# A change to a kernel

A Trainium2 kernel in raw Bass. Each change is traced through the code before it is run; then its result is given, and at the end why.

## The inputs

From the reference program:

~~~python
D_MODEL = 1024
BATCH = 1
SEQ = 512
DEPTH = 2
D_MIX = D_MODEL
GROUP = D_MIX // 4
HEAD_DIM = 64
N_HEADS = GROUP // HEAD_DIM
D_IN = 10 * GROUP
CONV_WIDTH = 31
RET_CHUNK = 128
RET_ROT_THETA = 10000.0
MOBA_BLOCK = 256
MOBA_TOPK = 3
MOBA_QCHUNK = 64
ROPE_THETA = 500000.0
ROT_DIM = HEAD_DIM // 4
POOL_WINDOWS = (2, 4, 8, 16)
POOL_GROUP = GROUP // len(POOL_WINDOWS)
D_FF = -(-8 * D_MODEL // (3 * 256)) * 256
NEG = -1e30
kernel_name = "hybrid_parallel_conv_ret_moba_pool"
_drawn_inputs = setup_inputs
def setup_inputs(seed: int = 0) -> dict:
    key = jax.random.key(seed)
    ks = jax.random.split(key, 24)
    f32 = jnp.float32
    nrm = lambda k, shp, sc: jax.random.normal(k, shp, f32) * sc
    L = DEPTH
    return {
        "x": nrm(ks[0], (BATCH, SEQ, D_MODEL), 1.0),
        "attn_pre_g": 1.0 + nrm(ks[1], (L, D_MODEL), 0.05),
        "w_in": nrm(ks[2], (L, D_MODEL, D_IN), D_MODEL ** -0.5),
        "conv_w": nrm(ks[3], (L, CONV_WIDTH, GROUP), CONV_WIDTH ** -0.5),
        "conv_b": nrm(ks[4], (L, GROUP), 0.02),
        "conv_ln_g": 1.0 + nrm(ks[5], (L, GROUP), 0.05),
        "conv_ln_b": nrm(ks[6], (L, GROUP), 0.02),
        "ret_gn_g": 1.0 + nrm(ks[7], (L, GROUP), 0.05),
        "ret_gn_b": nrm(ks[8], (L, GROUP), 0.02),
        "pool_w": nrm(ks[9], (L, len(POOL_WINDOWS), POOL_GROUP, POOL_GROUP), POOL_GROUP ** -0.5),
        "pool_b": nrm(ks[10], (L, GROUP), 0.02),
        "pool_scale": 1.0 + nrm(ks[11], (L, GROUP), 0.1),
        "w_out": nrm(ks[12], (L, D_MIX, D_MODEL), D_MIX ** -0.5),
        "attn_post_g": 1.0 + nrm(ks[13], (L, D_MODEL), 0.05),
        "ffn_pre_g": 1.0 + nrm(ks[14], (L, D_MODEL), 0.05),
        "w_gate": nrm(ks[15], (L, D_MODEL, D_FF), D_MODEL ** -0.5),
        "w_up": nrm(ks[16], (L, D_MODEL, D_FF), D_MODEL ** -0.5),
        "w_down": nrm(ks[17], (L, D_FF, D_MODEL), D_FF ** -0.5),
        "ffn_post_g": 1.0 + nrm(ks[18], (L, D_MODEL), 0.05),
    }
def setup_inputs(seed=0):
    import zlib
    import numpy as np
    out = dict(_drawn_inputs(seed))
    spreads = {}
    factors = {'conv_ln_b': 4.734, 'ret_gn_b': 5.349, 'pool_b': 2.938}
    for name, (base, spread) in spreads.items():
        noise = np.random.default_rng([zlib.crc32(name.encode()), seed]).standard_normal(out[name].shape)
        drawn = base * np.exp(spread * noise) if base else spread * noise
        out[name] = __import__('jax').numpy.asarray(drawn.astype(out[name].dtype))
    for name, factor in factors.items():
        out[name] = (out[name] * factor).astype(out[name].dtype)
    return out
~~~

## The kernel

This version passes the check below. Parts that the changes do not touch are left out, as marked.

~~~python
import math
from contextlib import ExitStack
import concourse.bass as bass
from concourse import mybir
F32 = mybir.dt.float32
F16 = mybir.dt.float16
BF16 = mybir.dt.bfloat16
I32 = mybir.dt.int32
ALU = mybir.AluOpType
ACT = mybir.ActivationFunctionType
AX_X = mybir.AxisListType.X
P = 128
DM = 1024
S = 512
L = 2
KT = DM // P
HALF = S // 2
NT = S // P
G = DM // 4
HD = 64
NH = G // HD
CW = 31
FF = 2816
FT = FF // P
WINDOWS = (2, 4, 8, 16)
SLOT = 2048
PARTS = 4
RAW = SLOT // PARTS
NRAW = 4
EARLY = 2 * PARTS
RING = 8
W_SCALE = 1024.0
A_SCALE = 32.0
UNSCALE = 1.0 / (W_SCALE * A_SCALE)
# ... lines 35 to 43 stand in the diff
GU0 = OUT0 + N_OUT
DN0 = GU0 + N_GU
SLOTS = DN0 + N_DN
GU_HEAD = 4
DN_TAIL = 4
HALVES = ((0, 1), (2, 3))
# ... lines 50 to 56 stand in the diff
UNITS += [(DN0, (t,)) for t in (2, 3, 0, 1)]
# ... lines 58 to 64 stand in the diff
HIDDEN_AT = {(f, t): i for i, (f, tiles) in enumerate(HIDDEN) for t in tiles}
PAIR = (0, 2, 6, 4)
assert len(UNIT_AT) == NT * SLOTS
TICK0 = []
# ... lines 69 to 103 stand in the diff
PAR_COLS = 0
for name, cols in (("cw", 2 * CW), ("cb", 2),
                   ("lng", 2), ("lnb", 2), ("gng", 2), ("gnb", 2), ("pb", 2), ("ps", 2)):
    PAR[name] = PAR_COLS
    PAR_COLS += cols
# ... lines 109 to 111 left out
             ("gng", "gng", 2, 1.0 / RS), ("pbs", "pb", 2, 1.0))
for name, _, cols, _ in PARX_FROM:
    PARX[name] = PARX_COLS
    PARX_COLS += cols
# ... lines 116 to 123 stand in the diff
def trunk_program(nc, x, weights, params, gains, pool_w, consts, out):
    with ExitStack() as ctx:
        def sb(name, shape, dt=F32):
            return ctx.enter_context(nc.sbuf_tensor(name, shape, dt))
        def sem(name):
            return ctx.enter_context(nc.semaphore(name))
        xs = sb("xs", [P, NT, DM])
        hT = sb("hT", [P, 2, KT, S], F16)
# ... lines 132 to 139 left out
        ring = sb("ring", [P, RING, 2, SLOT], F16)
        U = sb("U", [P, FT * S])
# ... lines 142 to 147 left out
        ps = ctx.enter_context(nc.psum_tensor("ps", [P, 8 * 512], F32))
        bank = [ps[:, 512 * i:512 * (i + 1)] for i in range(8)]
        def C(name):
            at = CST[name]
            nxt = min([v for v in CST.values() if v > at] + [CST_COLS])
            return cst[:, at:nxt]
        ident, tri = C("ident"), C("tri")
        ident16, neg16 = C("ident16").bitcast(BF16), C("neg16").bitcast(BF16)
        fT = U[:, :].bitcast(F16).rearrange("p (h f t) -> p h f t", h=2, f=FT)
        def carve(buf, sizes):
            at, got = 0, []
            for n in sizes:
# ... lines 160 to 178 stand in the diff
        pr = pr_w.rearrange("p (b t) -> p b t", b=2)
        pT = pT_w.rearrange("p (b j t) -> p b j t", b=2, j=NT)
        t2_w, t4_w, t8, pooled_w = carve(Z, [2 * (HALF + 14), 2 * (HALF + 12), HALF + 8, 2 * HALF])
# ... lines 182 to 199 left out
        def half(s):
            return slice(HALF * s, HALF * (s + 1))
        def span(tiles):
            return slice(P * tiles[0], P * (tiles[-1] + 1))
        def tok(t):
            return slice(P * t, P * (t + 1))
        def b256(b):
            return bank[b][:, :].rearrange("p (c t) -> p c t", c=2)
        def b128(b):
            return bank[b][:, :].rearrange("p (c t) -> p c t", c=4)
# ... lines 210 to 220 left out
        x_in = [sem(f"x_in{t}") for t in range(NT)]
        zeros_sb = sem("zeros_sb")
        hi_split = sem("hi_split")
        lo_split = sem("lo_split")
        unit_done = sem("unit_done")
        mqT_sb = sem("mqT_sb")
        dve_tick = sem("dve_tick")
# ... lines 228 to 232 left out
        hT_ps = sem("hT_ps")
        h_hi = sem("h_hi")
        h_lo = sem("h_lo")
# ... lines 236 to 242 stand in the diff
        retS_sb = sem("retS_sb")
        retO_ps = sem("retO_ps")
        retO_sb = sem("retO_sb")
# ... lines 246 to 265 left out
        pool_u = sem("pool_u")
        pool_sb = sem("pool_sb")
        poolY_ps = sem("poolY_ps")
# ... lines 269 to 278 stand in the diff
        mM = sem("mM")
        mP = sem("mP")
        mPT_ps = sem("mPT_ps")
# ... lines 282 to 296 left out
        def unit_no(l, slot, s):
            return l * NU + UNIT_AT[(slot, 2 * s + 1)] + 1
        def tile_no(l, slot, t):
            return l * NU + UNIT_AT[(slot, t)] + 1
# ... lines 301 to 304 left out
        def hs(l, s):
            return 2 * l + s + 1
        def ts(l, t):
            return NT * l + t + 1
        def ths(l, t, h):
            return NH * (NT * l + t) + h + 1
        def fno(l, f, t):
# ... lines 312 to 317 stand in the diff
                return b256(b)[:, 0, :], b256(b)[:, 1, :]
            b = 2 * (f % 2)
            return bank[b][:, :], bank[b + 1][:, :]
        def yno(kind, l, t):
            return NT * (2 * l + (kind == "fpost")) + t
        def xno(kind, l, t):
            return NT * (2 * l + (kind == "fpre")) + t
        def raw_part(i):
            return slice(RAW * i, RAW * (i + 1))
# ... lines 327 to 334 left out
        def _(sp):
            def gain_load(g, l):
                sp.dma_start(gbc[:, g % 2, :], gains[l, g, :, :]).then_inc(gain_in[g % 2], 16)
            sp.dma_start(xs[:, 0, :], x[tok(0), :]).then_inc(x_in[0], 16)
            gain_load(1, 0)
            sp.dma_start(ident, consts[:, 0:P]).then_inc(ident_in, 16)
            sp.dma_start(xs[:, 1, :], x[tok(1), :]).then_inc(x_in[1], 16)
            for n in range(PARTS * L * SLOTS):
# ... lines 343 to 345 left out
                dst, landed, _ = raw_home(n)
                if n >= PARTS + EARLY + NRAW:
                    sp.wait_ge(lo_split, n - NRAW + 1)
                elif n >= PARTS + EARLY:
                    sp.wait_ge(lo_split, n - EARLY - NRAW + 1)
                sp.dma_start(dst, weights[n, :, :]).then_inc(landed, 16)
                if n == 2 * PARTS - 1:
                    for t in range(2, NT):
                        sp.dma_start(xs[:, t, :], x[tok(t), :]).then_inc(x_in[t], 16)
                if n == 3 * PARTS - 1:
                    sp.dma_start(cst[:, P:], consts[:, P:]).then_inc(consts_in, 16)
                    sp.wait_ge(dve_tick, 1)
# ... lines 358 to 361 left out
                if at == PARTS * (GU0 + 3) - 1:
                    sp.wait_ge(mPT_ps, ths(l, NT - 1, NH - 1))
                    gain_load(0, l)
                    sp.wait_ge(mPV, ths(l, NT - 1, NH - 1))
                    gain_load(3, l)
                if at == PARTS * (GU0 + 20) - 1:
                    sp.wait_ge(x_upd, yno("post", l, NT - 1) + 1)
                    gain_load(2, l)
                    if l + 1 < L:
                        sp.wait_ge(xn_sb, xno("fpre", l, NT - 1) + 1)
                        gain_load(1, l + 1)
            for i in range(2 * NT):
                t, cols = i // 2, slice(512 * (i % 2), 512 * (i % 2 + 1))
                sp.wait_ge(out_ready, i + 1)
                sp.dma_start(out[tok(t), cols], xs[:, t, cols]).then_inc(stored, 16)
            sp.wait_ge(stored, 32 * NT)
        SCALED = L * (len(PARX_FROM) + 1)
        @block.gpsimd
        def _(pool):
# ... lines 381 to 386 left out
            for l in range(L):
                cw = par[:, l, PAR["cw"]:PAR["cw"] + 2 * CW]
                nc.gpsimd.tensor_scalar(cw, cw, 0.5 * UNSCALE, 1.0, ALU.mult, ALU.mult).then_inc(setup_done, 1)
# ... lines 390 to 395 left out
        def _(pe):
            mm = nc.tensor.matmul
            freed_by = [None] * 8
            def take(b, sem, value):
                if freed_by[b] is not None:
                    pe.wait_ge(*freed_by[b])
                freed_by[b] = (sem, value)
            def split3(dst, w, a, first, last, weights_still, **kw):
                for i, (pw, pa) in enumerate(((0, 0), (0, 1), (1, 0))):
                    st, mv_ = (w[pw], a[pa]) if weights_still else (a[pa], w[pw])
                    ins = mm(dst, st, mv_, start=first and i == 0, stop=last and i == 2, **kw)
# ... lines 407 to 425 stand in the diff
                    "p (k n) -> p k n", k=KT if wide else 2) for p in range(2)]
# ... lines 427 to 450 stand in the diff
                    for b in ([unit_bank(slot, s)] if len(tiles) == 2 else [2 * (f % 2), 2 * (f % 2) + 1]):
                        take(b, *last_read(l, slot, s))
                    for c in range(2):
                        for k in range(KT):
                            if c or k:
                                between(KT * c + k)
                            cols = slice(P * c, P * (c + 1))
                            last = split3(dst[c], [w[0][:, k, cols], w[1][:, k, cols]],
                                          [hT[:, 0, k, span(tiles)], hT[:, 1, k, span(tiles)]],
                                          k == 0, k == KT - 1, True)
                else:
# ... lines 462 to 469 left out
                    for i, (m, c) in enumerate([(i // 2, i % 2) if final else (i % 2, i // 2) for i in range(4)]):
# ... lines 471 to 475 left out
                        cols = slice(512 * m, 512 * (m + 1))
                        last = split3(bank[PAIR[t] + m][:, :], [w[0][:, c, cols], w[1][:, c, cols]],
                                      [src[:, 0, k, tok(t)], src[:, 1, k, tok(t)]], n == 0 and c == 0,
                                      c == 1 and n == (N_OUT if kind == "post" else N_DN) - 1, False)
                        if final and i == 1:
                            last.then_inc(dn_half, 1)
                last.then_inc(unit_done, 1)
            def h_T(kind, l, t):
                n = xno(kind, l, t)
                pe.wait_ge(xn_sb, n + 1)
                for b in (PAIR[t], PAIR[t] + 1):
                    take(b, h_lo, n + 1)
                for k in range(KT):
                    last = transpose(b128(PAIR[t] + k // 4)[:, k % 4, :], xn[t % 2][:, P * k:P * (k + 1)])
                last.then_inc(hT_ps, 1)
# ... lines 491 to 497 stand in the diff
                        last = transpose(b128(4)[:, 2 * q + c, :], qk[:, q, t % 2, P * c:P * (c + 1)])
                last.then_inc(retT_ps, 1)
            def ret_S(l, t):
                pe.wait_ge(retT_sb, ts(l, t))
                take(6, retS_sb, 2 * ts(l, t) - 1)
                take(4, retS_sb, 2 * ts(l, t))
                for h in range(NH):
                    r = rows_of(h)
                    last = mm(b128((6, 4)[h % 2])[:, h // 2, :], rT[r, 2 + h // 2, :], rT[r, h // 2, :],
                              start=True, stop=True)
# ... lines 508 to 514 stand in the diff
                o = bank[5][:, 0:NH * HD].rearrange("p (h e) -> p h e", h=NH)
                for c in range(2):
                    for h in (2 * c, 2 * c + 1):
                        last = mm(o[:, h, :], sm[:, h, :], rv[:, t, HD * h:HD * (h + 1)], start=h == 0,
                                  stop=t == 0 and h == NH - 1, skip_group_check=True)
                    if t:
                        last = mm(bank[5][:, P * c:P * (c + 1)], rT[:, c, :], state[:, c, :], start=False,
                                  stop=c == 1, skip_group_check=True)
                if t < NT - 1:
                    take(6, state_sb, (NT - 1) * l + t + 1)
                    for c in range(2):
                        pc = slice(P * c, P * (c + 1))
                        last = mm(b128(6)[:, c, :], qk[:, 1, t % 2, pc], rv[:, t, pc], start=True, stop=True)
                last.then_inc(retO_ps, 1)
            def to_channels(b, src, done):
                for c in range(2):
                    for t in range(2):
                        last = transpose(b256(b)[:, c, tok(t)], src[:, t, P * c:P * (c + 1)])
                last.then_inc(done, 1)
            def ret_Y(l, s):
# ... lines 535 to 537 left out
            def conv_T(l, s):
                pe.wait_ge(conv_sb, hs(l, s))
                take(5, convN_sb, 2 * hs(l, s))
                for t in range(2):
                    for c in range(2):
                        last = transpose(b256(5)[:, t, P * c:P * (c + 1)], cacc[:, c, tok(t)])
                last.then_inc(convT_ps, 1)
            def conv_Y(l, s):
# ... lines 546 to 548 left out
            def pool_Y(l, s):
                pe.wait_ge(pool_sb, hs(l, s))
                pe.wait_ge(maps_in, 16 * 4 * L)
                take(6, pool_y32, 2 * hs(l, s))
                for c in range(2):
# ... lines 554 to 560 stand in the diff
                        last = transpose(b128(4)[:, 2 * q + c, :], mqk[:, q, t % 2, P * c:P * (c + 1)])
                last.then_inc(mT_ps, 1)
            def moba_S(l, t, h0):
                if h0 == 0:
                    pe.wait_ge(consts_in, 16)
                    pe.wait_ge(mqT_sb, ts(l, t))
                    pe.wait_ge(mkT_sb, ts(l, t))
# ... lines 568 to 575 left out
            def moba_PT(l, t, h):
                pe.wait_ge(mP, ths(l, t, h))
                take(5, mPT_sb, ths(l, t, h))
                for j in range(t + 1):
                    last = transpose(b128(5)[:, j, :], pr[:, h % 2, tok(j)])
                last.then_inc(mPT_ps, 1)
# ... lines 582 to 588 stand in the diff
                              mv[:, j, HD * h:HD * (h + 1)], start=j == 0, stop=j == t)
                last.then_inc(mPV, 1)
            def moba_Y(l, s):
                pe.wait_ge(mO_sb, ts(l, 2 * s + 1))
                take(5, moba_y, hs(l, s))
                to_channels(5, mo, mY_ps)
            def moba_stage(l, s, k):
# ... lines 596 to 642 left out
        def _(act):
            A = nc.scalar.activation
            def copy(dst, src, scale=1.0):
                return A(dst, src, ACT.Copy, scale=scale)
# ... lines 647 to 682 left out
            def glu_tanh(l, s):
                act.wait_ge(unit_done, unit_no(l, CONV_G, s))
                th_free((hb_sb, hs(l, s)))
                A(th, b256(unit_bank(CONV_G, s)), ACT.Tanh, scale=0.5 * UNSCALE).then_inc(glu_th, 1)
            def rg_tanh(l, s):
                act.wait_ge(unit_done, unit_no(l, RG, s))
                th_free((ret_g, hs(l, s)))
                A(th, b256(unit_bank(RG, s)), ACT.Tanh, scale=0.5 * UNSCALE).then_inc(rg_th, 1)
            def affine(dst, src, scale, bias):
                return A(dst, src, ACT.Identity, scale=scale, bias=bias)
            def conv_scale(l, s):
# ... lines 694 to 696 left out
                for t in range(2):
                    affine(cn[:, t, :], b256(5)[:, t, :], rsy[:, 8 + t:9 + t], nmr[:, 8 + t:9 + t]).then_inc(convN_sb, 1)
# ... lines 699 to 703 left out
            def ret_affine(l, s):
# ... lines 705 to 707 left out
                for c in range(2):
                    affine(rz[:, c, :], b256(5)[:, c, :], px(l, "gng", c), par_col(l, "gnb", c)).then_inc(ret_z, 1)
# ... lines 710 to 725 left out
            def from_unit(l, slot, s, dst, done):
                act.wait_ge(unit_done, unit_no(l, slot, s))
                copy(dst, b256(unit_bank(slot, s)), UNSCALE).then_inc(done, 1)
            def ret_T_copy(l, t):
                act.wait_ge(retT_ps, ts(l, t))
                if l or t:
                    act.wait_ge(retO_ps, ts(l, t) - 1)
                copy(rT, b128(4)).then_inc(retT_sb, 1)
            def ret_O_copy(l, t):
                act.wait_ge(retO_ps, ts(l, t))
# ... lines 736 to 755 stand in the diff
                act.wait_ge(mM, i)
                if i > 2:
                    act.wait_ge(mPT_ps, i - 2)
                if ts(l, t) > 2:
                    act.wait_ge(mO_sb, ts(l, t) - 2)
# ... lines 761 to 764 left out
            def m_PT_copy(l, t, h):
# ... lines 766 to 769 left out
                copy(pT[:, h % 2, 0:t + 1, :], b128(5)[:, 0:t + 1, :]).then_inc(mPT_sb, 1)
            def m_stage(l, s, k):
                def th_of(g, i):
                    return 2 * s + g // 2, 2 * (g % 2) + i
                if 1 <= k <= 4:
                    m_PT_copy(l, *th_of(k - 1, 0))
                if k <= 3:
                    m_exp(l, *th_of(k, 0))
                    m_exp(l, *th_of(k, 1))
                if 1 <= k <= 4:
                    m_PT_copy(l, *th_of(k - 1, 1))
            def silu(l, f, tiles):
                n = fno(l, f, tiles[0])
                act.wait_ge(unit_done, tile_no(l, GU0 + f, tiles[0]))
                if n > 2:
                    act.wait_ge(f_sb, n - 2)
                A(sil[:, n % 2, 0:P * len(tiles)], gu_tiles(f, tiles)[0], ACT.Silu,
                  scale=UNSCALE).then_inc(sil_done, 1)
            def hidden_hi(l, f, tiles):
                n = fno(l, f, tiles[0])
                act.wait_ge(f_sb, n)
                copy(fT[:, 0, f, span(tiles)], fbuf[:, n % 2, 0:P * len(tiles)]).then_inc(f_hi, 1)
            def hidden_steps(l, i0, i1):
                for i in range(i0, i1):
                    f, tiles = HIDDEN[i]
# ... lines 795 to 799 left out
            def split_hi(*slots):
                for n in slots:
                    if n >= L * SLOTS:
                        continue
                    if n >= RING:
                        act.wait_ge(unit_done, slot_free(n - RING))
                    for part in range(PARTS):
# ... lines 807 to 809 left out
                        copy(ring[:, n % RING, 0, raw_part(part)], src, W_SCALE).then_inc(hi_split, 1)
# ... lines 811 to 818 left out
            for l in range(L):
                square_x("pre", l, 2)
                square_y("fpost", l - 1, 3)
                square_x("pre", l, 3)
# ... lines 823 to 844 stand in the diff
                m_stage(l, 0, 4)
                split_hi(z + 9)
                hi_of(b256(5), mY_ps, 4, l, 0, A_SCALE, moba_hi)
                m_T_copy(l, 3)
# ... lines 849 to 862 stand in the diff
                split_hi(z + 13)
                ret_O_copy(l, 1)
# ... lines 865 to 871 stand in the diff
                rg_tanh(l, 0)
                hi_of(b256(5), mY_ps, 4, l, 1, A_SCALE, moba_hi)
                ret_affine(l, 0)
# ... lines 875 to 920 left out
            for m in range(2):
                act.wait_ge(*((dn_half, 1) if m == 0 else (unit_done, tile_no(L - 1, SLOTS - 1, NT - 1))))
# ... lines 923 to 927 left out
        def _(dve):
            V = nc.vector
            ticks = [0]
            def tick(ins):
                ins.then_inc(dve_tick, 1)
                ticks[0] += 1
                return ticks[0]
# ... lines 935 to 968 left out
            def split_lo(*slots):
                for slot in slots:
                    if slot >= L * SLOTS:
                        continue
                    for part in range(PARTS):
                        split_lo_part(slot, part)
# ... lines 975 to 1059 left out
            def conv(l, s, n):
# ... lines 1061 to 1067 left out
                for i in range(taps_done[(l, s)], min(taps_done[(l, s)] + n, 2 * CW)):
# ... lines 1069 to 1073 left out
                    else:
                        after(tap_tick[c])
                        ins = V.scalar_tensor_tensor(out=cacc[:, c, :], in0=src, scalar=w,
                                                     in1=cacc[:, c, :], op0=ALU.mult, op1=ALU.add)
                    if i == 2 * CW - 1:
                        ins.then_inc(conv_sb, 1)
# ... lines 1080 to 1108 left out
            scratch_read = []
            def rotate(out_, u, cos, sin, n, w):
                ma = m1[:, 0:2 * n * w].rearrange("p (a h d) -> p a h d", a=n, h=2)
                mb = m2[:, 0:2 * n * w].rearrange("p (a h d) -> p a h d", a=n, h=2)
                for sem_, value in scratch_read:
                    dve.wait_ge(sem_, value)
                tick(V.tensor_tensor(ma, u, cos.unsqueeze(2).to_broadcast([P, n, 2, w]), ALU.mult))
                tick(V.scalar_tensor_tensor(out=mb[:, :, 0, :], in0=u[:, :, 1, :], scalar=-1.0, in1=sin,
                                            op0=ALU.mult, op1=ALU.mult))
# ... lines 1118 to 1151 stand in the diff
                    dve.wait_ge(retO_ps, ts(l, t) - 1)
                smv = sm.rearrange("p (c two) t -> p two c t", two=2)
                for e, b in ((0, 6), (1, 4)):
                    V.tensor_tensor(smv[:, e, :, :], b128(b)[:, 0:2, :],
                                    tri.unsqueeze(1).to_broadcast([P, 2, P]), ALU.mult).then_inc(retS_sb, 1)
            def ret_state(l, t):
                dve.wait_ge(retO_ps, ts(l, t))
                if t == 0:
                    after(zeroed[0])
                else:
                    dve.wait_ge(state_sb, (NT - 1) * l + t)
                for i in range(2):
                    r = slice(HD * i, HD * i + HD)
                    ins = V.tensor_tensor(state[r, :, r], state[r, :, r], b128(6)[r, 0:2, r], ALU.add)
                    if i == 0:
                        tick(ins)
                    else:
                        ins.then_inc(state_sb, 1)
            def ret_norm(l, s, fill=None):
                dve.wait_ge(retO_sb, ts(l, 2 * s + 1))
# ... lines 1172 to 1198 left out
            def pool_windows(l, s):
                dve.wait_ge(pool_u, hs(l, s))
# ... lines 1201 to 1262 left out
            def hidden_steps(l, i0, i1):
                for i in range(i0, i1):
                    f, tiles = HIDDEN[i]
# ... lines 1266 to 1271 left out
            def zero(l):
                dve.wait_ge(unit_done, unit_no(l, CONV_A, 0))
# ... lines 1274 to 1288 left out
            for l in range(L):
# ... lines 1290 to 1292 left out
                norm_x("pre", l, 3)
                split_lo(z + 4)
                h_lo_of("pre", l, 2)
# ... lines 1296 to 1301 stand in the diff
                split_lo(z + 7)
                conv(l, 0, 18)
                m_max(l, 0, 0)
# ... lines 1305 to 1311 stand in the diff
                m_max(l, 0, 3)
                conv(l, 0, 11)
                m_max(l, 1, 0)
# ... lines 1315 to 1318 left out
                m_max(l, 1, 2)
                conv(l, 0, 2)
                m_max(l, 1, 3)
# ... lines 1322 to 1328 stand in the diff
                conv(l, 0, 2 * CW)
                lo_of(b256(5), moba_hi, 4, l, 0, A_SCALE, moba_y)
# ... lines 1331 to 1337 stand in the diff
                conv(l, 1, 1)
                split_lo(z + 10)
                zero(l)
                ret_mask(l, 0)
                conv_out(l, 0)
                split_lo(z + 11)
                conv(l, 1, 2)
                ret_state(l, 0)
                conv(l, 1, 1)
                lo_of(ybuf, conv_hi, 0, l, 0, 0.5 * A_SCALE, conv_y)
                m_max(l, 3, 0)
                m_max(l, 3, 1)
                split_lo(z + 12)
                conv(l, 1, 2)
# ... lines 1352 to 1363 stand in the diff
                conv(l, 1, 3)
                pool_windows(l, 0)
                conv(l, 1, 9)
# ... lines 1367 to 1426 left out
def constants():
    import numpy as np
    c = np.zeros((P, CST_COLS), np.float32)
    def put(name, a):
        c[:, CST[name]:CST[name] + a.shape[1]] = a
# ... lines 1432 to 1437 left out
    put("neg16", as_bfloat16(np.where(i[None, :] > i[:, None], -1e30, 0.0)))
    pos = np.arange(S, dtype=np.float64)
    gamma = 1.0 - 2.0 ** (-5.0 - np.arange(NH))
    grow = gamma[None, :] ** (pos[:, None] + 1.0)
# ... lines 1442 to 1451 stand in the diff
    adj = np.ones((P, 2, 16))
    for g, w in enumerate(WINDOWS):
        rows = slice(HD * (g % 2), HD * (g % 2) + HD)
        adj[rows, g // 2, :] = w / np.minimum(np.arange(16) + 1.0, w)
    put("adj", adj.reshape(P, 32))
    return c
def kernel(x, attn_pre_g, w_in, conv_w, conv_b, conv_ln_g, conv_ln_b, ret_gn_g, ret_gn_b, pool_w, pool_b,
# ... lines 1459 to 1461 left out
    from concourse.bass_utils import run_bass_kernel_spmd
    w_in, w_out, w_gate, w_up, w_down = map(np.asarray, (w_in, w_out, w_gate, w_up, w_down))
    weights = np.empty((L, SLOTS, P, SLOT), np.float32)
# ... lines 1465 to 1470 stand in the diff
    gu = np.stack([w_gate.reshape(L, KT, P, FT, P), w_up.reshape(L, KT, P, FT, P)], axis=4)
    weights[:, GU0:DN0] = gu.transpose(0, 3, 2, 1, 4, 5).reshape(L, N_GU, P, SLOT)
    weights[:, DN0:] = w_down.reshape(L, N_DN, 2, P, DM).transpose(0, 1, 3, 2, 4).reshape(L, N_DN, P, SLOT)
    weights = np.ascontiguousarray(weights.reshape(L * SLOTS, P, PARTS, RAW).transpose(0, 2, 1, 3)).reshape(
# ... lines 1475 to 1493 left out
~~~

## The check

Each version is built for the chip and then run in the instruction-level simulator with its race detector on. The run must end, and the outputs must be finite and agree with the reference within bounds. A version can fail by a data race, a semaphore race, a deadlock, NaN or inf, wrong values, a read of memory that it has not written, or a refusal by the build. The simulator fills memory that was never written with NaN and refuses most reads of bytes that still belong to an earlier tile. The race detector takes semaphore waits and drains, with what follows from them, as order. Queue order serves between TensorE's matmuls and transposes, except in the row-tile case below; on another engine it does not order a compute instruction's write after an earlier compute instruction's read, whatever the distance. It also counts as data races, when nothing orders them, two engines on one PSUM bank and 32-partition quadrant, reads included; two matmuls from different row tiles of one tiling mode into one bank and quadrant; and two Pool instructions in which different Q7 cores both read or both write the same 16 partitions, the cores being counted from each operand's start partition. A wait on an engine's compute instruction covers its earlier compute instructions. Most reads of SBUF or PSUM bytes last written under another tensor's name are refused, padding included.

## Change 1, to the kernel above

~~~diff
--- before.py
+++ after.py
@@ -35,9 +35,9 @@
 RSQRT_MAGIC = float(0x5F3759DF)
 RS = -8192.0
 RN = -1024.0 / 27.0
-MQ, MK, CONV_A, CONV_G, MV, RQ, RK, RV, POOL, RG = range(10)
+MQ, MK, CONV_A, CONV_G, MV, RV, RQ, RK, POOL, RG = range(10)
 BLOCK_OF = {CONV_A: 0, CONV_G: 1, RQ: 2, RK: 3, RV: 4, POOL: 9, MQ: 6, MK: 7, MV: 8, RG: 5}
-TOKEN_MAJOR = (RQ, RK, RV, MQ, MK, MV)
+PAIRS = {MQ: MK, MV: RV, RQ: RK}
 IN_GROUPS = (range(0, 4), range(4, 8), range(8, 10))
 N_IN, N_OUT, N_GU, N_DN = 10, 4, FT, FT // 2
 OUT0 = N_IN
@@ -50,7 +50,12 @@
 TILES = (0, 1, 2, 3)
 UNITS = []
 for group in IN_GROUPS:
-    UNITS += [(c, HALVES[s]) for s in range(2) for c in group]
+    for tiles in HALVES:
+        for c in group:
+            if c in PAIRS:
+                UNITS += [(c, (t,)) for t in tiles]
+            elif c not in PAIRS.values():
+                UNITS.append((c, tiles))
 UNITS += [(OUT0 + c, (t,)) for t in TILES for c in range(N_OUT)]
 UNITS += [(GU0 + c, HALVES[s]) for s in range(2) for c in range(GU_HEAD)]
 UNITS += [(GU0 + c, TILES) for c in range(GU_HEAD, N_GU)]
@@ -58,7 +63,7 @@
 UNITS += [(DN0 + c, (t,)) for c in range(1, N_DN - DN_TAIL) for t in TILES]
 UNITS += [(DN0 + c, (t,)) for t in TILES for c in range(N_DN - DN_TAIL, N_DN)]
 NU = len(UNITS)
-UNIT_AT = {(slot, t): i for i, (slot, tiles) in enumerate(UNITS) for t in tiles}
+UNIT_AT = {(c, t): i for i, (slot, tiles) in enumerate(UNITS) for c in {slot, PAIRS.get(slot, slot)} for t in tiles}
 FIRST_OF = {slot: min(UNIT_AT[slot, t] for t in TILES) for slot in range(SLOTS)}
 LAST_OF = {slot: max(UNIT_AT[slot, t] for t in TILES) for slot in range(SLOTS)}
 HIDDEN = [(slot - GU0, tiles) for slot, tiles in UNITS if GU0 <= slot < DN0]
@@ -69,35 +74,35 @@
 TICKS = 0
 for slot, tiles in UNITS:
     TICK0.append(TICKS)
-    TICKS += 2 * KT if slot < OUT0 or GU0 <= slot < DN0 else 4
+    TICKS += KT if slot in PAIRS else 2 * KT if slot < OUT0 or GU0 <= slot < DN0 else 4
 OUT_TICK = TICK0[FIRST_OF[OUT0]]
 GU_TICK = TICK0[FIRST_OF[GU0]]
 DN_TICK = TICK0[UNIT_AT[DN0 + N_DN - DN_TAIL, 0]]
 AT = [
     {
-        ("pre_T", 2): 57, ("pre_T", 3): 58, ("moba_T", 0): 96, ("moba_T", 1): 107, ("moba_stage", 0): 124,
-        ("moba_stage", 1): 134, ("moba_T", 2): 150, ("moba_stage", 2): 158, ("moba_stage", 3): 164,
-        ("moba_stage", 4): 174, ("moba_stage", 5): 176, ("moba_Y", 0): 179, ("moba_T", 3): 180,
-        ("moba_stage", 6): 184, ("conv_T", 0): 186, ("moba_stage", 7): 208, ("ret_T", 0): 211,
-        ("conv_Y", 0): 211, ("ret_S", 0): 212, ("ret_O", 0): 217, ("ret_T", 1): 219, ("moba_stage", 8): 221,
-        ("ret_S", 1): 225, ("ret_O", 1): 229, ("moba_stage", 9): 258, ("ret_T", 2): 277,
-        ("moba_stage", 10): 280, ("ret_S", 2): 280, ("moba_stage", 11): 285, ("moba_Y", 1): 293,
-        ("ret_Y", 0): 299, ("ret_T", 3): 302, ("pool_Y", 0): 304, ("ret_O", 2): 304, ("ret_S", 3): 307,
-        ("ret_O", 3): 310, ("conv_T", 1): 315, ("conv_Y", 1): 327, ("ret_Y", 1): 343, ("pool_Y", 1): 350,
-        ("fpre_T", 0): 372, ("fpre_T", 1): 374, ("fpre_T", 2): 415, ("fpre_T", 3): 438, ("pre_T", 0): 955,
-        ("pre_T", 1): 965,
+        ("pre_T", 2): 41, ("pre_T", 3): 42, ("moba_T", 0): 64, ("moba_T", 1): 75, ("moba_stage", 0): 92,
+        ("moba_stage", 1): 99, ("moba_T", 2): 107, ("moba_stage", 2): 111, ("moba_stage", 3): 114,
+        ("moba_stage", 4): 119, ("moba_stage", 5): 120, ("moba_Y", 0): 121, ("moba_T", 3): 122,
+        ("moba_stage", 6): 124, ("conv_T", 0): 125, ("moba_stage", 7): 136, ("ret_T", 0): 137,
+        ("conv_Y", 0): 137, ("ret_S", 0): 138, ("ret_O", 0): 140, ("ret_T", 1): 141, ("moba_stage", 8): 142,
+        ("ret_S", 1): 144, ("ret_O", 1): 146, ("moba_stage", 9): 162, ("ret_T", 2): 181,
+        ("moba_stage", 10): 184, ("ret_S", 2): 184, ("moba_stage", 11): 189, ("moba_Y", 1): 197,
+        ("ret_Y", 0): 203, ("ret_T", 3): 206, ("pool_Y", 0): 208, ("ret_O", 2): 208, ("ret_S", 3): 211,
+        ("ret_O", 3): 214, ("conv_T", 1): 219, ("conv_Y", 1): 231, ("ret_Y", 1): 247, ("pool_Y", 1): 254,
+        ("fpre_T", 0): 276, ("fpre_T", 1): 278, ("fpre_T", 2): 319, ("fpre_T", 3): 342, ("pre_T", 0): 859,
+        ("pre_T", 1): 869,
     },
     {
-        ("pre_T", 2): 0, ("pre_T", 3): 31, ("moba_T", 0): 65, ("moba_T", 1): 82, ("moba_stage", 0): 106,
-        ("moba_stage", 1): 116, ("moba_T", 2): 124, ("moba_stage", 2): 144, ("moba_stage", 3): 151,
-        ("moba_T", 3): 159, ("moba_stage", 4): 160, ("moba_stage", 5): 161, ("moba_Y", 0): 165,
-        ("moba_stage", 6): 170, ("conv_T", 0): 172, ("moba_stage", 7): 198, ("ret_T", 0): 202,
-        ("conv_Y", 0): 204, ("ret_S", 0): 205, ("ret_O", 0): 211, ("ret_T", 1): 212, ("moba_stage", 8): 218,
-        ("ret_S", 1): 223, ("ret_O", 1): 227, ("moba_stage", 9): 254, ("ret_T", 2): 273, ("ret_S", 2): 277,
-        ("moba_stage", 10): 278, ("moba_stage", 11): 282, ("moba_Y", 1): 290, ("ret_Y", 0): 296,
-        ("pool_Y", 0): 297, ("ret_T", 3): 297, ("ret_O", 2): 302, ("ret_S", 3): 305, ("ret_O", 3): 311,
-        ("conv_T", 1): 313, ("conv_Y", 1): 328, ("ret_Y", 1): 341, ("pool_Y", 1): 347, ("fpre_T", 0): 374,
-        ("fpre_T", 1): 378, ("fpre_T", 2): 409, ("fpre_T", 3): 435, ("pre_T", 0): 948, ("pre_T", 1): 964,
+        ("pre_T", 2): 0, ("pre_T", 3): 15, ("moba_T", 0): 48, ("moba_T", 1): 57, ("moba_stage", 0): 74,
+        ("moba_stage", 1): 84, ("moba_T", 2): 92, ("moba_stage", 2): 104, ("moba_stage", 3): 107,
+        ("moba_T", 3): 111, ("moba_stage", 4): 112, ("moba_stage", 5): 112, ("moba_Y", 0): 114,
+        ("moba_stage", 6): 117, ("conv_T", 0): 118, ("moba_stage", 7): 131, ("ret_T", 0): 133,
+        ("conv_Y", 0): 134, ("ret_S", 0): 134, ("ret_O", 0): 137, ("ret_T", 1): 138, ("moba_stage", 8): 141,
+        ("ret_S", 1): 143, ("ret_O", 1): 145, ("moba_stage", 9): 159, ("ret_T", 2): 177, ("ret_S", 2): 181,
+        ("moba_stage", 10): 182, ("moba_stage", 11): 186, ("moba_Y", 1): 194, ("ret_Y", 0): 200,
+        ("pool_Y", 0): 201, ("ret_T", 3): 201, ("ret_O", 2): 206, ("ret_S", 3): 209, ("ret_O", 3): 215,
+        ("conv_T", 1): 217, ("conv_Y", 1): 232, ("ret_Y", 1): 245, ("pool_Y", 1): 251, ("fpre_T", 0): 278,
+        ("fpre_T", 1): 282, ("fpre_T", 2): 313, ("fpre_T", 3): 339, ("pre_T", 0): 852, ("pre_T", 1): 868,
     },
 ]
 PAR = {}
@@ -116,8 +121,8 @@
 CST = {}
 CST_COLS = 0
 for name, cols in (("ident", P), ("tri", P), ("ident16", P // 2),
-                   ("neg16", P // 2), ("rqc", NT * NH * 32), ("rqs", NT * NH * 32),
-                   ("rkc", NT * NH * 32), ("rks", NT * NH * 32), ("mc", NT * NH * 8), ("ms", NT * NH * 8),
+                   ("neg16", P // 2), ("rc", NT * 2 * NH * 32), ("rs", NT * 2 * NH * 32),
+                   ("mc", NT * NH * 8), ("ms", NT * NH * 8),
                    ("adj", 2 * 16)):
     CST[name] = CST_COLS
     CST_COLS += cols
@@ -160,19 +165,19 @@
                 got.append(buf[:, at:at + n])
                 at += n
             return got
-        (ycat_w, ubuf_w, rv_w, mv_w, mqk_w, mkT_w, mqT_w, o_w, th_w, state_w) = carve(
-            U, [KT * S, 2 * (16 + S), NT * G, NT * G, 2 * 2 * G, 2 * S, 2 * 2 * P, 2 * G, 2 * HALF, 2 * P])
+        (ycat_w, ubuf_w, v_w, mqk_w, mkT_w, mqT_w, o_w, th_w, state_w) = carve(
+            U, [KT * S, 2 * (16 + S), 2 * NT * G, 2 * 2 * G, 2 * S, 2 * 2 * P, 2 * G, 2 * HALF, 2 * P])
         ycat = ycat_w.bitcast(F16).rearrange("p (h k t) -> p h k t", h=2, k=KT)
         ubuf = ubuf_w.rearrange("p (c t) -> p c t", c=2)
-        rv = rv_w.rearrange("p (t c) -> p t c", t=NT)
-        mv = mv_w.rearrange("p (t c) -> p t c", t=NT)
-        mqk = mqk_w.rearrange("p (q t c) -> p q t c", q=2, t=2)
+        v = v_w.rearrange("p (t v c) -> p v t c", t=NT, v=2)
+        mv, rv = v[:, 0, :, :], v[:, 1, :, :]
+        mqk = mqk_w.rearrange("p (t q c) -> p q t c", t=2, q=2)
         mkT = mkT_w.rearrange("p (c t) -> p c t", c=2)
         mqT = mqT_w.rearrange("p (b c t) -> p b c t", b=2, c=2)
         osb = o_w.rearrange("p (t c) -> p t c", t=2)
         th = th_w.rearrange("p (c t) -> p c t", c=2)
         qk_w, rT_w, sm_w = carve(R, [2 * 2 * G, 4 * P, 4 * P])
-        qk = qk_w.rearrange("p (q t c) -> p q t c", q=2, t=2)
+        qk = qk_w.rearrange("p (t q c) -> p q t c", t=2, q=2)
         rT = rT_w.rearrange("p (c t) -> p c t", c=4)
         sm = sm_w.rearrange("p (h t) -> p h t", h=4)
         pr_w, pT_w = gbc[:, 0, :], gbc[:, 1, :]
@@ -236,7 +241,7 @@
         glu_th = sem("glu_th")
         hb_sb = sem("hb_sb")
         rot_done = sem("rot_done")
-        rv_sb = sem("rv_sb")
+        v_sb = sem("v_sb")
         retT_ps = sem("retT_ps")
         retT_sb = sem("retT_sb")
         retS_ps = sem("retS_ps")
@@ -269,10 +274,8 @@
         pool_y32 = sem("pool_y32")
         pool_hi = sem("pool_hi")
         pool_y = sem("pool_y")
-        mq_sb = sem("mq_sb")
-        mk_sb = sem("mk_sb")
+        mqk_sb = sem("mqk_sb")
         mrot = sem("mrot")
-        mv_sb = sem("mv_sb")
         mT_ps = sem("mT_ps")
         mkT_sb = sem("mkT_sb")
         mS_ps = sem("mS_ps")
@@ -312,6 +315,10 @@
             return len(HIDDEN) * l + HIDDEN_AT[(f, t)] + 1
         def unit_bank(slot, s):
             return UNIT_AT[(slot, 2 * s)] % 4
+        def tile_bank(slot, t):
+            return bank[UNIT_AT[(slot, t)] % 4][:, :]
+        def of_tile(buf, t):
+            return buf[:, 2 * G * t:2 * G * (t + 1)]
         def gu_tiles(f, tiles):
             if len(tiles) == 2:
                 b = unit_bank(GU0 + f, tiles[0] // 2)
@@ -407,19 +414,18 @@
                 return ins
             def transpose(dst, src):
                 return nc.tensor.transpose(dst, src, ident)
+            def pair_read(l, slot, t):
+                return {MQ: mqk_sb, MV: v_sb, RQ: rot_done}[slot], ts(l, t)
             def last_read(l, slot, s):
                 if slot >= GU0:
                     return f_sb, fno(l, slot - GU0, 2 * s)
-                return {CONV_A: (hb_sb, hs(l, s)), CONV_G: (glu_th, hs(l, s)), RQ: (rot_done, 2 * hs(l, s) - 1),
-                        RK: (rot_done, 2 * hs(l, s)), RV: (rv_sb, hs(l, s)), POOL: (pool_u, hs(l, s)),
-                        MQ: (mq_sb, hs(l, s)), MK: (mk_sb, hs(l, s)), MV: (mv_sb, hs(l, s)),
+                return {CONV_A: (hb_sb, hs(l, s)), CONV_G: (glu_th, hs(l, s)), POOL: (pool_u, hs(l, s)),
                         RG: (ret_g, hs(l, s))}[slot]
             def unit(l, i, between):
                 slot, tiles = UNITS[i]
                 s, t = tiles[0] // 2, tiles[0]
                 between(0)
-                by_parts = l == 0 and i == 0
-                if FIRST_OF[slot] == i and not by_parts:
+                if FIRST_OF[slot] == i and slot not in PAIRS:
                     pe.wait_ge(lo_split, PARTS * (l * SLOTS + slot + 1))
                 wide = slot < OUT0 or GU0 <= slot < DN0
                 w = [ring[:, (l * SLOTS + slot) % RING, p, :].rearrange(
@@ -427,24 +433,28 @@
                 pre = {0: "pre", GU0: "fpre"}.get(slot)
                 if pre == "fpre":
                     pe.wait_ge(h_lo, xno(pre, l, tiles[-1]) + 1)
-                if slot < OUT0:
+                if slot in PAIRS:
+                    if pre:
+                        pe.wait_ge(h_lo, xno(pre, l, t) + 1)
+                    take(i % 4, *pair_read(l, slot, t))
+                    for k in range(KT):
+                        if k:
+                            between(k)
+                        if FIRST_OF[slot] == i:
+                            pe.wait_ge(lo_split, PARTS * (l * SLOTS + slot) + k + 1)
+                        r, cols = (l * SLOTS + slot + k // PARTS) % RING, raw_part(k % PARTS)
+                        last = split3(bank[i % 4][:, :], [ring[:, r, 0, cols], ring[:, r, 1, cols]],
+                                      [hT[:, 0, k, tok(t)], hT[:, 1, k, tok(t)]], k == 0, k == KT - 1, False)
+                elif slot < OUT0:
                     b = unit_bank(slot, s)
                     take(b, *last_read(l, slot, s))
                     for c in range(2):
                         for k in range(KT):
                             if c or k:
                                 between(KT * c + k)
-                            if pre and k == 0:
-                                pe.wait_ge(h_lo, xno(pre, l, tiles[c]) + 1)
-                            if by_parts and c == 0 and k % 2 == 0:
-                                pe.wait_ge(lo_split, k // 2 + 1)
-                            if slot in TOKEN_MAJOR:
-                                cols, rows = slice(0, G), tok(2 * s + c)
-                            else:
-                                cols, rows = slice(P * c, P * (c + 1)), half(s)
+                            cols, rows = slice(P * c, P * (c + 1)), half(s)
                             last = split3(b256(b)[:, c, :], [w[0][:, k, cols], w[1][:, k, cols]],
-                                          [hT[:, 0, k, rows], hT[:, 1, k, rows]],
-                                          k == 0, k == KT - 1, slot not in TOKEN_MAJOR)
+                                          [hT[:, 0, k, rows], hT[:, 1, k, rows]], k == 0, k == KT - 1, True)
                 elif wide:
                     f = slot - GU0
                     dst = gu_tiles(f, tiles)
@@ -491,7 +501,7 @@
             def rows_of(h):
                 return slice(HD * (h % 2), HD * (h % 2) + HD)
             def ret_T(l, t):
-                pe.wait_ge(rot_done, 2 * hs(l, t // 2))
+                pe.wait_ge(rot_done, ts(l, t))
                 take(4, retT_sb, ts(l, t))
                 for q in range(2):
                     for c in range(2):
@@ -508,7 +518,7 @@
                 last.then_inc(retS_ps, 1)
             def ret_O(l, t):
                 pe.wait_ge(retS_sb, 2 * ts(l, t))
-                pe.wait_ge(rv_sb, hs(l, t // 2))
+                pe.wait_ge(v_sb, ts(l, t))
                 if t:
                     pe.wait_ge(state_sb, (NT - 1) * l + t)
                 take(5, retO_sb, ts(l, t))
@@ -554,7 +564,7 @@
                     last = mm(b256(6)[:, c, :], bd[:, l, c, :], pooled[:, c, :], start=True, stop=True)
                 last.then_inc(poolY_ps, 1)
             def moba_T(l, t):
-                pe.wait_ge(mrot, hs(l, t // 2))
+                pe.wait_ge(mrot, ts(l, t))
                 take(4, mkT_sb, ts(l, t))
                 for q in range(2):
                     for c in range(2):
@@ -582,7 +592,7 @@
             def moba_O(l, t, h):
                 if h == 0:
                     take(7, mO_sb, ts(l, t))
-                    pe.wait_ge(mv_sb, hs(l, t // 2))
+                    pe.wait_ge(v_sb, ts(l, t))
                 pe.wait_ge(mPT_sb, ths(l, t, h))
                 for j in range(t + 1):
                     last = mm(bank[7][:, HD * h:HD * (h + 1)], pT[:, h % 2, j, :],
@@ -736,20 +746,21 @@
                 if hs(l, t // 2) > 1:
                     act.wait_ge(retY_ps, hs(l, t // 2) - 1)
                 copy(osb[:, t % 2, :], bank[5][:, 0:G]).then_inc(retO_sb, 1)
-            def moba_in(l, s, q):
-                slot, done = ((MQ, mq_sb), (MK, mk_sb))[q]
-                act.wait_ge(unit_done, unit_no(l, slot, s))
-                if l or s:
-                    act.wait_ge(mT_ps, ts(l, 2 * s) - 1)
-                copy(mqk[:, q, :, :], b256(unit_bank(slot, s)),
-                     UNSCALE * (HD ** -0.5 if q == 0 else 1.0)).then_inc(done, 1)
+            def moba_in(l, t):
+                act.wait_ge(unit_done, tile_no(l, MQ, t))
+                if ts(l, t) > 2:
+                    act.wait_ge(mT_ps, ts(l, t) - 2)
+                copy(of_tile(mqk_w, t % 2), tile_bank(MQ, t), UNSCALE).then_inc(mqk_sb, 1)
+            def v_in(l, t):
+                act.wait_ge(unit_done, tile_no(l, MV, t))
+                copy(of_tile(v_w, t), tile_bank(MV, t), UNSCALE).then_inc(v_sb, 1)
             def m_T_copy(l, t):
                 act.wait_ge(mT_ps, ts(l, t))
                 if ts(l, t) > 2:
                     act.wait_ge(mS_ps, ths(l, t, 3) - 2 * NH)
                 if l:
                     act.wait_ge(mS_ps, ths(l - 1, NT - 1, NH - 1))
-                copy(mqT[:, t % 2, :, :], b128(4)[:, 0:2, :]).then_inc(mqT_sb, 1)
+                copy(mqT[:, t % 2, :, :], b128(4)[:, 0:2, :], HD ** -0.5).then_inc(mqT_sb, 1)
                 copy(mkT[:, :, tok(t)], b128(4)[:, 2:4, :]).then_inc(mkT_sb, 1)
             def m_exp(l, t, h):
                 i = ths(l, t, h)
@@ -823,22 +834,23 @@
                 z = l * SLOTS
                 split_hi(z + 4)
                 h_hi_of("pre", l, 2)
-                moba_in(l, 0, 0)
+                moba_in(l, 0)
                 h_hi_of("pre", l, 3)
                 split_hi(z + 5)
-                moba_in(l, 0, 1)
+                moba_in(l, 1)
                 split_hi(z + 6)
                 glu_tanh(l, 0)
                 split_hi(z + 7)
                 m_T_copy(l, 0)
-                moba_in(l, 1, 0)
+                moba_in(l, 2)
                 split_hi(z + 8)
-                moba_in(l, 1, 1)
+                moba_in(l, 3)
                 m_T_copy(l, 1)
                 m_stage(l, 0, 0)
                 m_stage(l, 0, 1)
                 m_T_copy(l, 2)
-                from_unit(l, MV, 0, mv[:, 0:2, :], mv_sb)
+                v_in(l, 0)
+                v_in(l, 1)
                 glu_tanh(l, 1)
                 m_stage(l, 0, 2)
                 m_stage(l, 0, 3)
@@ -849,14 +861,14 @@
                 m_stage(l, 1, 0)
                 split_hi(z + 10)
                 conv_scale(l, 0)
-                from_unit(l, RV, 0, rv[:, 0:2, :], rv_sb)
                 m_stage(l, 1, 1)
                 ret_T_copy(l, 0)
                 conv_affine(l, 0)
                 split_hi(z + 11)
                 ret_O_copy(l, 0)
                 ret_T_copy(l, 1)
-                from_unit(l, MV, 1, mv[:, 2:4, :], mv_sb)
+                v_in(l, 2)
+                v_in(l, 3)
                 hi_of(ybuf, conv_y32, 0, l, 0, 0.5 * A_SCALE, conv_hi)
                 split_hi(z + 12)
                 m_stage(l, 1, 2)
@@ -865,7 +877,6 @@
                 m_stage(l, 1, 3)
                 from_unit(l, POOL, 0, ubuf[:, :, 16:16 + HALF], pool_u)
                 ret_T_copy(l, 2)
-                from_unit(l, RV, 1, rv[:, 2:4, :], rv_sb)
                 split_hi(z + 14)
                 m_stage(l, 1, 4)
                 ret_scale(l, 0)
@@ -1118,34 +1129,27 @@
                 tick(V.tensor_tensor(mb[:, :, 1, :], u[:, :, 0, :], sin, ALU.mult))
                 after()
                 return V.tensor_tensor(out_, ma, mb, ALU.add)
-            def table(name, s, w):
-                n = 2 * NH * w
-                return C(name)[:, s * n:(s + 1) * n].rearrange("p (a d) -> p a d", d=w)
-            def ret_rotate(l, s, q):
-                slot = (RQ, RK)[q]
-                dve.wait_ge(unit_done, unit_no(l, slot, s))
-                if l or s:
-                    dve.wait_ge(retO_ps, ts(l, 2 * s) - 1)
-                u = bank[unit_bank(slot, s)][:, :].rearrange("p (a h d) -> p a h d", h=2, d=32)
-                dst = qk[:, q, :, :].rearrange("p t (a h d) -> p (t a) h d", h=2, d=32)
-                rotate(dst, u, table(("rqc", "rkc")[q], s, 32), table(("rqs", "rks")[q], s, 32), 2 * NH,
-                       32).then_inc(rot_done, 1)
-                scratch_read[:] = [(rot_done, 2 * hs(l, s) - 1 + q)]
-            def moba_rotate(l, s):
-                dve.wait_ge(mq_sb, hs(l, s))
-                dve.wait_ge(mk_sb, hs(l, s))
-                if s == 0:
+            def ret_rotate(l, t):
+                dve.wait_ge(unit_done, tile_no(l, RQ, t))
+                if ts(l, t) > 2:
+                    dve.wait_ge(retO_ps, ts(l, t) - 2)
+                u = tile_bank(RQ, t).rearrange("p (a h d) -> p a h d", h=2, d=32)
+                dst = of_tile(qk_w, t % 2).rearrange("p (a h d) -> p a h d", h=2, d=32)
+                n = 2 * NH * 32
+                cos, sin = [C(name)[:, n * t:n * (t + 1)].rearrange("p (a d) -> p a d", d=32) for name in ("rc", "rs")]
+                rotate(dst, u, cos, sin, 2 * NH, 32).then_inc(rot_done, 1)
+                scratch_read[:] = [(rot_done, ts(l, t))]
+            def moba_rotate(l, t):
+                dve.wait_ge(mqk_sb, ts(l, t))
+                if t == 0:
                     dve.wait_ge(hT_ps, xno("pre", l, NT - 2) + 1)
                     dve.wait_ge(consts_in, 16)
-                for q in range(2):
-                    u = mqk[:, q, :, :].rearrange("p t (a d) -> p (t a) d", d=HD)[:, :, 0:16].rearrange(
-                        "p a (h d) -> p a h d", h=2)
-                    ins = rotate(u, u, table("mc", s, 8), table("ms", s, 8), 2 * NH, 8)
-                    if q == 0:
-                        scratch_read[:] = [(dve_tick, tick(ins))]
-                    else:
-                        ins.then_inc(mrot, 1)
-                        scratch_read[:] = [(mrot, hs(l, s))]
+                u = of_tile(mqk_w, t % 2).rearrange("p (a d) -> p a d", d=HD)[:, :, 0:16].rearrange(
+                    "p a (h d) -> p a h d", h=2)
+                cos, sin = [C(name)[:, NH * 8 * t:NH * 8 * t + 8].unsqueeze(1).to_broadcast([P, 2 * NH, 8])
+                            for name in ("mc", "ms")]
+                rotate(u, u, cos, sin, 2 * NH, 8).then_inc(mrot, 1)
+                scratch_read[:] = [(mrot, ts(l, t))]
             def ret_mask(l, t):
                 dve.wait_ge(retS_ps, ts(l, t))
                 if l or t:
@@ -1296,6 +1300,7 @@
                 h_lo_of("pre", l, 3)
                 split_lo(z + 5)
                 moba_rotate(l, 0)
+                moba_rotate(l, 1)
                 split_lo(z + 6)
                 glu(l, 0)
                 conv(l, 0, 10)
@@ -1305,7 +1310,8 @@
                 conv(l, 0, 1)
                 m_max(l, 0, 1)
                 conv(l, 0, 1)
-                moba_rotate(l, 1)
+                moba_rotate(l, 2)
+                moba_rotate(l, 3)
                 m_max(l, 0, 2)
                 conv(l, 0, 2)
                 split_lo(z + 8)
@@ -1322,7 +1328,7 @@
                 conv(l, 0, 1)
                 m_norm(l, 0)
                 conv(l, 0, 5)
-                ret_rotate(l, 0, 0)
+                ret_rotate(l, 0)
                 conv(l, 0, 1)
                 m_norm(l, 1)
                 split_lo(z + 9)
@@ -1331,7 +1337,7 @@
                 m_max(l, 2, 0)
                 m_max(l, 2, 1)
                 conv_norm(l, 0, lambda: conv(l, 1, 1))
-                ret_rotate(l, 0, 1)
+                ret_rotate(l, 1)
                 conv(l, 1, 1)
                 m_max(l, 2, 2)
                 m_max(l, 2, 3)
@@ -1352,12 +1358,12 @@
                 ret_mask(l, 1)
                 conv(l, 1, 1)
                 split_lo(z + 13)
-                ret_rotate(l, 1, 0)
+                ret_rotate(l, 2)
                 ret_state(l, 1)
                 ret_norm(l, 0, lambda: conv(l, 1, 1))
                 conv(l, 1, 2)
                 m_max(l, 3, 2)
-                ret_rotate(l, 1, 1)
+                ret_rotate(l, 3)
                 m_max(l, 3, 3)
                 conv(l, 1, 4)
                 m_norm(l, 2)
@@ -1442,10 +1448,9 @@
     cos, sin = rotary_table(HD, 10000.0, np)
     def tiles(a):
         return a.reshape(NT, P, -1).transpose(1, 0, 2).reshape(P, -1)
-    for name, trig, decay in (("rqc", cos, grow * UNSCALE), ("rqs", sin, grow * UNSCALE),
-                              ("rkc", cos, UNSCALE * HD ** -0.5 / grow),
-                              ("rks", sin, UNSCALE * HD ** -0.5 / grow)):
-        put(name, tiles(trig[:, None, :] * decay[:, :, None]))
+    decay = np.stack([grow * UNSCALE, UNSCALE * HD ** -0.5 / grow], axis=1)
+    for name, trig in (("rc", cos), ("rs", sin)):
+        put(name, tiles(trig[:, None, None, :] * decay[:, :, :, None]))
     mcos, msin = rotary_table(HD // 4, 500000.0, np)
     for name, trig in (("mc", mcos), ("ms", msin)):
         put(name, tiles(np.repeat(trig[:, None, :], NH, axis=1)))
@@ -1465,6 +1470,9 @@
     by_col = w_in.reshape(L, KT, P, N_IN, G)
     for slot, blk in BLOCK_OF.items():
         weights[:, slot] = by_col[:, :, :, blk].transpose(0, 2, 1, 3).reshape(L, P, SLOT)
+    for slot, other in PAIRS.items():
+        both = by_col[:, :, :, [BLOCK_OF[slot], BLOCK_OF[other]]].reshape(L, 2, KT // 2, P, 2 * G)
+        weights[:, slot:slot + 2] = both.transpose(0, 1, 3, 2, 4).reshape(L, 2, P, SLOT)
     out_k = [k + c for k in (4, 0, 2, 6) for c in range(2)]
     weights[:, OUT0:GU0] = w_out.reshape(L, KT, P, DM)[:, out_k].reshape(L, N_OUT, 2, P, DM).transpose(
         0, 1, 3, 2, 4).reshape(L, N_OUT, P, SLOT)
~~~

### Trace

1. Hunks in order.
- Constants: RV moves to slot 5, RQ to 6, RK to 7. `PAIRS = {MQ: MK, MV: RV, RQ: RK}`.
- UNITS: a pair becomes one unit per token tile. `UNIT_AT` names both slots of a pair.
- Ticks: a pair unit costs KT = 8. Both AT tables are re-timed.
- CST: four retention tables become `rc` and `rs`.
- Views: `mqk`, `qk` and `v` become tile-major over both operands.
- Semaphores: `v_sb` and `mqk_sb` replace `rv_sb`, `mv_sb`, `mq_sb` and `mk_sb`.
- Helpers: `tile_bank`, `of_tile`, `pair_read`.
- PE: a new pair branch with 512-column outputs, and per-tile waits in `ret_T`, `ret_O`, `moba_T` and `moba_O`.
- ACT: `moba_in(l, t)`, `v_in(l, t)`, and the scale HD ** -0.5 moved into `m_T_copy`.
- ACT schedule: `v_in(l, 0)` and `v_in(l, 1)` replace the MV copy; `v_in(l, 2)` and `v_in(l, 3)` come later.
- DVE: per-tile rotations, placed in its schedule.
- Host: tables, and weights for pairs.

2. Unit list by hand, with bank i % 4 and starting ticks.
- 0: MQ t0, tick 0. 1: MQ t1, 8. 2: CONV_A s0, 16. 3: CONV_G s0, 32.
- 4: MQ t2, 48. 5: MQ t3, 56. 6: CONV_A s1, 64. 7: CONV_G s1, 80.
- 8: MV t0, 96. 9: MV t1, 104. 10: RQ t0, 112. 11: RQ t1, 120.
- 12 and 13: MV t2 and t3, 128 and 136. 14 and 15: RQ t2 and t3, 144 and 152.
- 16 to 19: POOL and RG, 160 to 223. OUT starts at 224.
The count stays 20, and `len(UNIT_AT) == NT * SLOTS` holds because slots 1, 5 and 7 are added through `PAIRS.get`. The total falls by 96 ticks, as in `("ret_Y", 0)`: 299 to 203. This closes.

3. Do the weights agree with the PE's indexing? The host gives [L, 2, P, 4, 512]: k 0..3 in the first slot and 4..7 in the second. PE reads slot + k // 4, part k % 4, each 512 columns wide. The first use waits `PARTS * (l * SLOTS + slot) + k + 1`: for MV 17 at k = 0 and 24 at k = 7. Each part holds one k, so the count fits. The output is 512 fp32 columns, one bank, which the Trainium skill's page "PSUM — Partial Sum Buffer" allows. One start at k = 0 opens one group per bank. Closed.

4. Layouts. A pair bank holds 256 columns of the first operand, then 256 of the second. `of_tile(mqk_w, t % 2)` is 512 contiguous columns, and `p (t q c)` reads them as q, c. The view `v` has v = 0 for MV and v = 1 for RV, the order of the pair. `rc` holds t, q, head, 32, matching `n = 2 * NH * 32 = 256` per tile. Its size is 1024, equal to the two tables it replaces. The `mc` tile holds four identical head copies, so its first 8 columns broadcast correctly. Values close.

5. Reuse of the rings. `moba_in` for t = 2 waits mT_ps 1 and for t = 3 waits mT_ps 2, so the tile with the same parity has been transposed. `ret_rotate` waits retO_ps ts - 2, and that increment of `ret_O` follows both readers of `qk` for that tile on PE. Both rotations record `scratch_read` with their final semaphore. PE takes bank 0 for unit 4 after mqk_sb 1, and bank 1 for unit 5 after mqk_sb 2. No race is visible here.

6. Early progress. Layer 0 has `("pre_T", 2)` at 41, inside unit 3, while unit 4 comes later, so h_lo for tile 2 can arrive. ACT reaches `moba_in(l, 2)` after `m_T_copy(l, 0)`; moba_T 0 is at 64 and needs mrot 1, from DVE after mqk_sb 1. `moba_in(l, 3)` needs unit 5 done and moba_T 1 at 75. These advance.

7. The next ACT lines are `m_T_copy(l, 1)`, `m_stage(l, 0, 0)`, `m_stage(l, 0, 1)`, `m_T_copy(l, 2)`, `v_in(l, 0)`, `v_in(l, 1)`, `glu_tanh(l, 1)`, `m_stage(l, 0, 2)`. `v_in(l, 1)` runs `act.wait_ge(unit_done, tile_no(l, MV, t))`, that is UNIT_AT[(4, 1)] + 1 = 10. It needs unit 9 complete, and `last.then_inc(unit_done, 1)` sits after all eight k. The old copy needed only old unit 8, complete before tick 144. Has the PE anything inside unit 9 that needs `m_stage(l, 0, 2)`?

8. Unit 9 spans ticks 104 to 111. `between(k)` is called before the k-th product. In layer 0, moba_stage 2 is at 111, so it is issued at k = 7, before unit 9's last three matmuls. In layer 1, stage 2 is at 104, at `between(0)`, and stage 3 is at 107, at k = 3. The old numbers were 158 and, in layer 1, 144 and 151, all after old unit 8.

9. Stage contents. The bodies of `between` and of PE's `moba_stage` are left out. ACT's side shows the pairing: stage k copies probabilities of `th_of(k - 1, 0)`, runs exp for group k, then copies `th_of(k - 1, 1)`. For k = 2 the copies are tile 0, heads 2 and 3. PE's `moba_PT` has `take(5, mPT_sb, ths(l, t, h))`, so the transpose of head 3 waits until head 2's copy has left bank 5. That copy is in `m_stage(l, 0, 2)`, behind `v_in(l, 1)`. If PE's stage 2 holds both transposes, as ACT's stage does, layer 0 closes this cycle:
- PE at tick 111 waits mPT_sb 3;
- ACT waits unit_done 10;
- unit_done 10 needs PE past tick 111.

10. Could stage 2 split its transposes so that only head 2's falls inside? Layer 1 tests that with less room. Stage 3 at tick 107 is also inside unit 9 of that layer. With the same pairing it transposes tile 1, head 0, and `pe.wait_ge(mP, ths(l, t, h))` needs the exp of group 2, in ACT's `m_stage(l, 0, 2)`. Even with transposes lagging one more stage, stage 3 would need head 3 of tile 0 after head 2's copy through bank 5. ACT stands at unit_done 30, and unit 9 of layer 1 is unfinished. The wait cannot be met either way.

11. Can another engine free it? `unit_done` is raised only at the end of a PE unit, and ACT's instructions after `v_in(l, 1)` stay behind its wait. The Trainium skill's page "PSUM — Partial Sum Buffer" calls ScalarE's queue strict FIFO and has MATMULs start and complete in program order. DVE cannot write mPT_sb or mP in ACT's place. The suspicion stands.

12. Remaining places. Slot 12's hi split needs MV's last unit 13, after `v_in(l, 3)`, which needs the same unit; units 12 and 13 take banks 0 and 1 after v_sb for tiles 0 and 1. No further cycle shows there. `ret_O` for tile 1 at 146 needs only v_sb 2.

13. Weighing: values, layouts, bank reuse and weight order agree. The fault is the tick halving combined with a V copy that now waits for the second tile's unit, while attention stages needing later ACT work sit inside that unit. It does not depend on timing, and is met in layer 0 at tick 111 or at the latest in layer 1 at tick 107. The reservation is the unprinted `moba_stage`. The forecast is a deadlock between PE and ACT.

Verdict before the run: it deadlocks (chance of passing: 8 in 100).

### Result

The version deadlocked.

~~~text
DeadlockException: Deadlock detected!
simulate(): machine quiescent with 26 timeline(s) still parked — deadlock:
  core 0 I-12204: parked on SemWait { wait: SyncWait { sync_type: semaphore, id: 96, ant_name: Some("barrier_Pool_Activation_PE_DVE_SP_gather"), wait_mode: sem_ge_imm, wait_value: Some(4), wait_reg: None }, receive_overhead_ns: 8 }
  core 0 I-1344: parked on SemWait { wait: SyncWait { sync_type: semaphore, id: 168, ant_name: Some("mPT_sb"), wait_mode: sem_ge_imm, wait_value: Some(3), wait_reg: None }, receive_overhead_ns: 29 }
  core 0 I-138: parked on SemWait { wait: SyncWait { sync_type: semaphore, id: 112, ant_name: Some("lo_split"), wait_mode: sem_ge_imm, wait_value: Some(37), wait_reg: None }, receive_overhead_ns: 0 }
  core 0 I-7709: parked on SemWait { wait: SyncWait { sync_type: semaphore, id: 113, ant_name: Some("unit_done"), wait_mode: sem_ge_imm, wait_value: Some(10), wait_reg: None }, receive_overhead_ns: 8 }
  core 0 I-9574: parked on SemWait { wait: SyncWait { sync_type: semaphore, id: 124, ant_name: Some("glu_th"), wait_mode: sem_ge_imm, wait_value: Some(2), wait_reg: None }, receive_overhead_ns: 7 }
[cut]
~~~

## Why change 1 failed

Another version passed the same check. Against the failing version (the hunks that bear on the fault; 2 others are left out):

~~~diff
--- before.py
+++ after.py
@@ -850,10 +824,10 @@
                 m_stage(l, 0, 1)
                 m_T_copy(l, 2)
                 v_in(l, 0)
-                v_in(l, 1)
                 glu_tanh(l, 1)
                 m_stage(l, 0, 2)
                 m_stage(l, 0, 3)
+                v_in(l, 1)
                 m_stage(l, 0, 4)
                 split_hi(z + 9)
                 hi_of(b256(5), mY_ps, 4, l, 0, A_SCALE, moba_hi)
@@ -868,13 +842,13 @@
                 ret_O_copy(l, 0)
                 ret_T_copy(l, 1)
                 v_in(l, 2)
-                v_in(l, 3)
                 hi_of(ybuf, conv_y32, 0, l, 0, 0.5 * A_SCALE, conv_hi)
+                m_stage(l, 1, 2)
                 split_hi(z + 12)
-                m_stage(l, 1, 2)
                 split_hi(z + 13)
                 ret_O_copy(l, 1)
                 m_stage(l, 1, 3)
+                v_in(l, 3)
                 from_unit(l, POOL, 0, ubuf[:, :, 16:16 + HALF], pool_u)
                 ret_T_copy(l, 2)
                 split_hi(z + 14)
~~~

The machine stops in a wait cycle between ACT and PE. In layer 0 ACT stands at `v_in(l, 1)`: `act.wait_ge(unit_done, tile_no(l, MV, t))` is UNIT_AT[(MV, 1)] + 1 = 9 + 1 = 10, the printed `unit_done` 10. That increment follows unit 9, ticks 104 to 111. PE issues `("moba_stage", 2): 111` from `between(7)`, before the unit's last products, and parks on `mPT_sb` 3. Only `m_PT_copy(l, 0, 2)`, in ACT's `m_stage(l, 0, 2)`, raises it to 3, and this stands behind `v_in(l, 1)`. The parked `glu_th` 2 likely belongs to DVE, since `glu_tanh(l, 1)` is behind the same wait. PE's stage body is not printed; the message supplies its wait.

Before the change, ACT's MV copy needed old unit 8, over by tick 143, and the stage came at 158 (144 in layer 1).

The first hunk shown cures this cycle by moving `v_in(l, 1)` after `m_stage(l, 0, 3)`. The second likewise moves `v_in(l, 3)` and `split_hi(z + 12)` behind `m_stage(l, 1, 2)`.

The deciding rule comes from code and message: a wait cannot precede, on its queue, the work its producer needs. The Trainium skill gives ScalarE a strict FIFO and MATMULs program order, so a chip would hang too (not run).

The trace in hindsight. Steps 7 to 9 decided it: unit 9, `unit_done` 10, stage 2 at tick 111 and `mPT_sb` 3 all match the message. Step 9 rested on the unprinted `moba_stage`, and the parked wait settles that.
Step 10 is false: "ACT stands at unit_done 30". NU counts every unit, 106, so layer 1's value is 116.
Step 12 is false: "No further cycle shows there". `v_in(l, 3)` waits `unit_done` 14, while stage 8 at 142 lies in unit 13 (136 to 143) and likely needs `m_stage(l, 1, 2)` behind it; not run. The passing version reorders these.
Step 12 also says `ret_O` "needs only v_sb 2"; it waits `retS_sb` 4 and `state_sb` 1 too.
Layer 1 was never reached.

To carry over. When units of a software-pipelined matmul stream are split or re-timed, list for each consumer wait the work interleaved inside the unit it waits for, and check that none of it needs an instruction behind that wait on the consumer's queue. Repeat this for every copy that was split, not only the first.
